# A change to a kernel

A Trainium2 kernel in Tile. Each change is traced through the code before it is run; then its result is given, and at the end why.

## The inputs

From the reference program:

~~~python
D_MODEL = 1024
BATCH = 1
SEQ = 512
DEPTH = 1
DEC_BATCH = 1
DEC_SEQ = 2048
PAST_LEN = 128
D_MIX = D_MODEL
D_A = D_MIX // 2
N_HEADS_A = 4
HEAD_A = D_A // N_HEADS_A
CHUNK_A = 128
D_B = D_MIX - D_A
N_HEADS_B = 4
HEAD_V_B = D_B // N_HEADS_B
D_K_B = D_B // 2
HEAD_K_B = D_K_B // N_HEADS_B
GATE_RANK = 16
GATE_NORMALIZER = 16.0
CHUNK_B = 64
EPS = 1e-6
SPLITS = [D_A, D_A, D_A, D_K_B, D_K_B, D_B, D_B, GATE_RANK, GATE_RANK]
D_IN = sum(SPLITS)
kernel_name = "hybrid_gmlp_gla_bidir_encoder"
_first_inputs = setup_inputs
_narrow_inputs = setup_inputs
_drawn_inputs = setup_inputs
def setup_inputs(seed: int = 0) -> dict:
    key = jax.random.key(seed)
    ks = jax.random.split(key, 16)
    f32 = jnp.float32
    nrm = lambda k, shape, scale: jax.random.normal(k, shape, f32) * scale
    return {
        "x_prompt": nrm(ks[0], (BATCH, SEQ, D_MODEL), 1.0),
        "x_sample": nrm(ks[1], (DEC_BATCH, DEC_SEQ, D_MODEL), 1.0),
        "norm_pre": 1.0 + nrm(ks[2], (DEPTH, D_MODEL), 0.02),
        "w_in": nrm(ks[3], (DEPTH, D_MODEL, D_IN), D_MODEL ** -0.5),
        "w_sp": nrm(ks[4], (DEPTH, N_HEADS_A, CHUNK_A, CHUNK_A), 0.5 * CHUNK_A ** -0.5),
        "b_sp": 1.0 + nrm(ks[5], (DEPTH, N_HEADS_A, CHUNK_A), 0.02),
        "g_v_a": 1.0 + nrm(ks[6], (DEPTH, D_A), 0.02),
        "w_gk_fwd": nrm(ks[7], (DEPTH, GATE_RANK, D_K_B), GATE_RANK ** -0.5),
        "b_gk_fwd": nrm(ks[8], (DEPTH, D_K_B), 0.01),
        "w_gk_bwd": nrm(ks[9], (DEPTH, GATE_RANK, D_K_B), GATE_RANK ** -0.5),
        "b_gk_bwd": nrm(ks[10], (DEPTH, D_K_B), 0.01),
        "g_norm_b": 1.0 + nrm(ks[11], (DEPTH, HEAD_V_B), 0.02),
        "w_out": nrm(ks[12], (DEPTH, D_MIX, D_MODEL), D_MIX ** -0.5),
        "norm_post": 1.0 + nrm(ks[13], (DEPTH, D_MODEL), 0.02),
    }
def setup_inputs(seed=0):
    import zlib
    import numpy as np
    out = dict(_first_inputs(seed))
    spreads = {}
    factors = {'b_sp': 33.92,
     'g_v_a': 63.549,
     'b_gk_fwd': 29.659,
     'b_gk_bwd': 27.66,
     'g_norm_b': 19.428,
     'norm_post': 11.011}
    for name, (base, spread) in spreads.items():
        noise = np.random.default_rng([zlib.crc32(name.encode()), seed]).standard_normal(out[name].shape)
        drawn = base * np.exp(spread * noise) if base else spread * noise
        out[name] = __import__('jax').numpy.asarray(drawn.astype(out[name].dtype))
    for name, factor in factors.items():
        out[name] = (out[name] * factor).astype(out[name].dtype)
    return out
def setup_inputs(seed=0):
    out = dict(_narrow_inputs(seed))
    wider = {'b_sp': 5.27, 'g_v_a': 5.45, 'g_norm_b': 5.3, 'norm_post': 3.1}
    for name, times in wider.items():
        mean = out[name].mean()
        out[name] = (mean + times * (out[name] - mean)).astype(out[name].dtype)
    return out
def setup_inputs(seed=0):
    import zlib
    import numpy as np
    out = dict(_drawn_inputs(seed))
    spreads = {}
    factors = {}
    for name, (base, spread) in spreads.items():
        noise = np.random.default_rng([zlib.crc32(name.encode()), seed]).standard_normal(out[name].shape)
        drawn = base * np.exp(spread * noise) if base else spread * noise
        out[name] = __import__('jax').numpy.asarray(drawn.astype(out[name].dtype))
    for name, factor in factors.items():
        out[name] = (out[name] * factor).astype(out[name].dtype)
    return out
~~~

## The kernel

This version passes the check below.

~~~python
from contextlib import ExitStack
import concourse.bass as bass
import concourse.tile as tile
from concourse import bass_isa, mybir
from concourse._compat import with_exitstack
from concourse.masks import make_identity
F32 = mybir.dt.float32
F32R = mybir.dt.float32r
F16 = mybir.dt.float16
I32 = mybir.dt.int32
AF = mybir.ActivationFunctionType
ALU = mybir.AluOpType
AX = mybir.AxisListType
P = 128
D = 1024
KC = 8
BT = 512
NB = 5
H = 4
DK = 64
EPS = 1e-6
GN = 16.0
COL_U, COL_V, COL_Z, COL_Q, COL_VB, COL_ZB, COL_LR = 0, 512, 1024, 1536, 2048, 2560, 3072
XS = 1024.0
WS = 16384.0
VS = 512.0
@with_exitstack
def tile_hybrid_gmlp_gla(ctx: ExitStack, tc: tile.TileContext, x_prompt, x_sample, norm_pre, w_in,
                         w_sp, b_sp, g_v_a, w_gk_fwd, b_gk_fwd, w_gk_bwd, b_gk_bwd, g_norm_b,
                         w_out, norm_post, y_prompt, y_sample):
    nc = tc.nc
    PSUM = bass.MemoryType.PSUM
    cp = ctx.enter_context(tc.tile_pool(name="const", bufs=1))
    wp = ctx.enter_context(tc.tile_pool(name="wpool", bufs=6))
    hp = ctx.enter_context(tc.tile_pool(name="hpool", bufs=2))
    bp = ctx.enter_context(tc.tile_pool(name="big", bufs=3))
    xp = ctx.enter_context(tc.tile_pool(name="xpool", bufs=2))
    tp = ctx.enter_context(tc.tile_pool(name="temps", bufs=1))
    sp = ctx.enter_context(tc.tile_pool(name="small", bufs=3))
    dp = ctx.enter_context(tc.tile_pool(name="scratch", bufs=1, space=bass.MemoryType.DRAM))
    pj = ctx.enter_context(tc.tile_pool(name="ps_proj", bufs=2, space=PSUM))
    pt = ctx.enter_context(tc.tile_pool(name="ps_tr", bufs=2, space=PSUM))
    psx = ctx.enter_context(tc.tile_pool(name="ps_sc", bufs=1, space=PSUM))
    po = ctx.enter_context(tc.tile_pool(name="ps_out", bufs=2, space=PSUM))
    def xrows(t, n):
        if t < 512:
            return x_prompt[0, t:t + n, :]
        return x_sample[0, t - 512:t - 512 + n, :]
    def yrows(t, n):
        if t < 512:
            return y_prompt[0, t:t + n, :]
        return y_sample[0, t - 512:t - 512 + n, :]
    scr = [dp.tile([P, 4, 5, BT], F32, name=f"scr{b}", tag=f"scr{b}") for b in range(NB)]
    ident = cp.tile([P, P], F32, name="ident")
    make_identity(nc, ident)
    neghalf = cp.tile([P, 4], F32, name="neghalf")
    nc.vector.memset(neghalf, -0.5)
    npre = cp.tile([P, KC], F32, name="npre")
    nc.sync.dma_start(out=npre, in_=norm_pre[0].rearrange("(k p) -> p k", p=P))
    anp = cp.tile([P, KC], F32, name="anp")
    nc.scalar.activation(anp, npre, AF.Abs)
    ones1 = cp.tile([1, P], F32, name="ones1")
    nc.vector.memset(ones1, 1.0)
    early, mains, aux, late = [], [], [], []
    def step(tasks, rev=False):
        for g in list(reversed(tasks) if rev else tasks):
            if next(g, "end") == "end":
                tasks.remove(g)
    def slot(main=None, new=(), first=(), rev=False, bg=0):
        early.extend(first)
        aux.extend(new)
        step(mains)
        step(early)
        step(aux, rev)
        work(bg)
        if main is not None:
            mains.append(main)
            next(main)
        for f in late:
            f()
        late.clear()
    hT = [None] * NB
    def x_square(xt, junk, name):
        ms = sp.tile([P, 1], F32, name=f"xms{name}", tag="xms", bufs=4)
        nc.scalar.activation(junk, xt, AF.Square, accum_out=ms)
        return ms
    def x_scale(ms):
        nc.vector.tensor_scalar(ms, ms, 1.0 / (D * XS * XS), EPS / (XS * XS), op0=ALU.mult, op1=ALU.add)
        nc.gpsimd.tensor_tensor(ms, ms, neghalf[:, 0:1], op=ALU.pow)
        return ms
    def x_split(b, i, xs, xt, ms):
        nc.scalar.activation(xs[:, 0, :], xt, AF.Copy, scale=ms)
        nc.vector.scalar_tensor_tensor(xs[:, 1, :], xt, ms, xs[:, 0, :], op0=ALU.mult, op1=ALU.subtract)
    def x_transpose(b, i, xs):
        for a in range(2):
            nc.sync.dma_start_transpose(out=hT[b][:, :, a, i * P:(i + 1) * P], in_=xs[:, a, :])
    def g_xprep(b, i, brief=False):
        xt = xp.tile([P, D], F32, name=f"x{b}_{i}", tag="x")
        nc.sync.dma_start(out=xt, in_=xrows(b * BT + i * P, P))
        yield
        xs = xp.tile([P, 2, D], F16, name=f"xs{b}_{i}", tag="x")
        ms = x_scale(x_square(xt, xs[:, 0, :], f"{b}_{i}"))
        if not brief:
            yield
        x_split(b, i, xs, xt, ms)
        yield
        if i == 0:
            hT[b] = hp.tile([P, KC, 2, BT], F16, name=f"hT{b}", tag="hT")
        x_transpose(b, i, xs)
    def x0_transpose(i, xt):
        trs = []
        for j in range(2):
            tr = pt.tile([P, 4, P], F32, name=f"xtr{i}_{j}", tag="tr")
            for k in range(4):
                nc.tensor.transpose(tr[:, k, :], xt[:, (4 * j + k) * P:(4 * j + k + 1) * P], ident)
            trs.append(tr)
        return trs
    def x0_hi(i, trs):
        for j in range(2):
            nc.scalar.activation(hT[0][:, 4 * j:4 * j + 4, 0, i * P:(i + 1) * P], trs[j], AF.Copy)
    def x0_lo(i, trs, j):
        nc.vector.tensor_tensor(hT[0][:, 4 * j:4 * j + 4, 1, i * P:(i + 1) * P], trs[j],
                                hT[0][:, 4 * j:4 * j + 4, 0, i * P:(i + 1) * P], op=ALU.subtract)
    def pow2_below(m2, name):
        nc.vector.tensor_scalar(m2, m2, 1e-30, None, op0=ALU.max)
        e = sp.tile([m2.shape[0], 1], F32, name=f"e_{name}", tag=f"s_e{m2.shape[0]}", bufs=2)
        nc.vector.tensor_scalar(e.bitcast(I32), m2.bitcast(I32), 0x7F800000, None, op0=ALU.bitwise_and)
        return e
    def row_bound(mx, name):
        nc.vector.tensor_tensor(mx, mx, anp, op=ALU.mult)
        m1 = sp.tile([P, 1], F32, name=f"m1_{name}", tag="s_m1", bufs=2)
        nc.vector.tensor_reduce(m1, mx, axis=AX.X, op=ALU.max)
        return m1
    def all_max(m1, name):
        m2 = sp.tile([P, 1], F32, name=f"m2_{name}", tag="s_m2", bufs=2)
        nc.gpsimd.partition_all_reduce(m2, m1, channels=P, reduce_op=bass_isa.ReduceOp.max)
        return m2
    def scales(e, name):
        inv = sp.tile([P, 1], F32, name=f"inv_{name}", tag="s_inv", bufs=2)
        nc.vector.reciprocal(inv, e)
        nps = sp.tile([P, KC], F32, name=f"nps_{name}", tag="s_nps", bufs=3)
        nc.vector.tensor_scalar(nps, npre, inv, WS, op0=ALU.mult, op1=ALU.mult)
        ev = cp.tile([P, 1], F32, name=f"ev_{name}")
        nc.vector.tensor_scalar(ev, e, 1.0 / (XS * WS), None, op0=ALU.mult)
        return nps, ev
    w_rows = w_in[0].rearrange("(k p) c -> p k c", p=P)
    def split_k(hi, lo, r, s):
        nc.scalar.activation(hi, r, AF.Copy, scale=s)
        nc.vector.scalar_tensor_tensor(lo, r, s, hi, op0=ALU.mult, op1=ALU.subtract)
    raws, rawt, W, EV, EVH = {}, {}, {}, {}, {}
    def wload(col, name, where, halves=(0, 1)):
        if 0 in halves:
            pool, tag = (wp, "W") if where == "W" else (hp, "hT")
            r = pool.tile([P, KC, 512], F32, name=f"raw_{name}", tag=tag)
            raws[name] = [r[:, k, :] for k in range(KC)]
            rawt[name] = r
        for j in halves:
            nc.sync.dma_start(out=rawt[name][:, 4 * j:4 * j + 4, :], in_=w_rows[:, 4 * j:4 * j + 4, col:col + 512])
    def g_wprep(name):
        mx = sp.tile([P, KC], F32, name=f"mx_{name}", tag="s_mx", bufs=2)
        pool, tag = (pt, "tr") if name == "zb" else (po, "ok")
        junk = pool.tile([P, 512], F32, name=f"absj_{name}", tag=tag)
        for k in range(0, KC, 2):
            nc.scalar.activation(junk, raws[name][k], AF.Abs, accum_out=mx[:, k:k + 1])
            if name == "zb" and k in (0, 4):
                nc.scalar.activation(junk, raws[name][k + 1], AF.Abs, accum_out=mx[:, k + 1:k + 2])
            else:
                nc.vector.tensor_reduce(mx[:, k + 1:k + 2], raws[name][k + 1], axis=AX.X, op=ALU.max,
                                        apply_absolute_value=True)
            yield
        m2 = all_max(row_bound(mx, name), name)
        yield
        nps, EV[name] = scales(pow2_below(m2, name), name)
        EVH[name] = cp.tile([P, 1], F32, name=f"evh_{name}")
        nc.gpsimd.tensor_scalar(EVH[name], EV[name], DK ** -0.5 if name == "qk" else 0.5, None, op0=ALU.mult)
        w = wp.tile([P, KC, 2, 512], F16, name=f"w_{name}", tag="W")
        W[name] = w
        pool_k = () if name == "zb" else (2, 5)
        for k in pool_k:
            nc.gpsimd.tensor_tensor(raws[name][k], raws[name][k], nps[:, k:k + 1].to_broadcast([P, 512]), op=ALU.mult)
        if pool_k:
            yield
        for n, k in enumerate([k for k in range(KC) if k not in pool_k]):
            split_k(w[:, k, 0, :], w[:, k, 1, :], raws[name][k], nps[:, k:k + 1])
            yield
            if pool_k and n % 3 == 2:
                k = pool_k[n // 3]
                nc.scalar.activation(w[:, k, 0, :], raws[name][k], AF.Copy)
                nc.gpsimd.tensor_tensor(w[:, k, 1, :], raws[name][k], w[:, k, 0, :], op=ALU.subtract)
                yield
    background = []
    def work(n):
        for _ in range(n):
            while background and next(background[0], "end") == "end":
                background.pop(0)
    def load_lr():
        raws["lr"] = tp.tile([P, KC, 32], F32, name="raw_lr", tag="ga")
        nc.sync.dma_start(out=raws["lr"], in_=w_rows[:, :, COL_LR:COL_LR + 32])
    def g_wprep_lr():
        r = raws["lr"]
        mx = sp.tile([P, KC], F32, name="mx_lr", tag="s_mx", bufs=2)
        nc.vector.tensor_reduce(mx, r, axis=AX.X, op=ALU.max, apply_absolute_value=True)
        m2 = all_max(row_bound(mx, "lr"), "lr")
        yield
        nps, EV["lr"] = scales(pow2_below(m2, "lr"), "lr")
        w = cp.tile([P, KC, 64], F16, name="w_lr")
        W["lr"] = w
        nc.vector.tensor_tensor(r, r, nps.rearrange("p (k o) -> p k o", o=1).to_broadcast([P, KC, 32]), op=ALU.mult)
        nc.scalar.activation(w[:, :, 0:32], r, AF.Copy)
        nc.vector.tensor_tensor(w[:, :, 32:64], r, w[:, :, 0:32], op=ALU.subtract)
    C = {}
    def load_consts():
        C["wsp_raw"] = tp.tile([P, H, P], F32, name="wsp_raw", tag="pr")
        nc.sync.dma_start(out=C["wsp_raw"], in_=w_sp[0].rearrange("h i j -> i h j"))
        C["gk_raw"] = tp.tile([16, 2, H, DK], F32, name="gk_raw", tag="kt")
        nc.sync.dma_start(out=C["gk_raw"][:, 0], in_=w_gk_fwd[0].rearrange("r (h d) -> r h d", d=DK))
        nc.sync.dma_start(out=C["gk_raw"][:, 1], in_=w_gk_bwd[0].rearrange("r (h d) -> r h d", d=DK))
        bgk = C["bgk"] = cp.tile([P, H], F32, name="bgk")
        nc.sync.dma_start(out=bgk[0:64], in_=b_gk_fwd[0].rearrange("(h p) -> p h", p=DK))
        nc.sync.dma_start(out=bgk[64:128], in_=b_gk_bwd[0].rearrange("(h p) -> p h", p=DK))
        bsp = C["bsp"] = cp.tile([P, H, P], F32, name="bsp")
        nc.sync.dma_start(out=bsp, in_=b_sp[0].partition_broadcast(P))
        gv = C["gv"] = cp.tile([P, H], F32, name="gv")
        nc.sync.dma_start(out=gv, in_=g_v_a[0].rearrange("(h p) -> p h", p=P))
        gnorm = C["gnorm"] = cp.tile([P, 1], F32, name="gnorm")
        nc.sync.dma_start(out=gnorm, in_=g_norm_b[0].rearrange("(p o) -> p o", o=1))
    def g_consts():
        jlec = cp.tile([P, P], F32, name="jlec")
        nc.gpsimd.memset(jlec, 1.0)
        nc.gpsimd.affine_select(out=jlec, in_=jlec, compare_op=ALU.is_ge, fill=0.0, base=0,
                                pattern=[[1, P]], channel_multiplier=-1)
        C["jmask"] = jlec.bitcast(I32).rearrange("p (o c) -> p o c", o=1).to_broadcast([P, H, P])
        C["smask"] = smask = cp.tile([P, 2 * BT], F16, name="smask")
        nc.gpsimd.memset(smask, 1.0)
        nc.gpsimd.memset(smask.rearrange("p (c t) -> p c t", t=P)[:, :, 0:1], 0.0)
        gk_hi = tp.tile([16, 2, H, DK], F32R, name="gk_hi", tag="ob")
        nc.scalar.activation(gk_hi, C["gk_raw"], AF.Copy)
        gk_lo = tp.tile([16, 2, H, DK], F32R, name="gk_lo", tag="S")
        nc.gpsimd.tensor_tensor(gk_lo, C["gk_raw"], gk_hi.bitcast(F32), op=ALU.subtract)
        wgs = tp.tile([P, H, 2, DK], F32, name="wgs", tag="t3")
        nc.gpsimd.memset(wgs, 0.0)
        yield
        for d in range(2):
            for j, part in enumerate((gk_hi, gk_lo, gk_hi)):
                r0 = 64 * d + 16 * j
                nc.sync.dma_start(out=wgs[r0:r0 + 16, :, d, :], in_=part[:, d].bitcast(F32))
        yield
        wg = C["wg"] = cp.tile([P, H, 2, DK], F32R, name="wg")
        nc.vector.tensor_copy(wg, wgs)
    def g_consts_sp():
        m_sp = sp.tile([P, 1], F32, name="m_sp", tag="s_m1", bufs=2)
        nc.vector.tensor_reduce(m_sp, C["wsp_raw"], axis=AX.XY, op=ALU.max, apply_absolute_value=True)
        m2 = all_max(m_sp, "sp")
        yield
        e_sp = pow2_below(m2, "sp")
        s_sp = sp.tile([P, 1], F32, name="s_sp", tag="s_inv", bufs=2)
        nc.vector.reciprocal(s_sp, e_sp)
        nc.vector.tensor_scalar(s_sp, s_sp, WS, None, op0=ALU.mult)
        nc.vector.tensor_scalar(C["gv"], C["gv"], e_sp, 1.0 / (WS * VS), op0=ALU.mult, op1=ALU.mult)
        wtr = pt.tile([P, H, P], F32, name="wtr", tag="tr")
        def mm():
            for h in range(H):
                nc.tensor.transpose(wtr[:, h, :], C["wsp_raw"][:, h, :], ident)
        late.append(mm)
        yield
        wspT = C["wspT"] = cp.tile([P, H, 2, P], F16, name="wspT")
        split_k(wspT[:, :, 0, :], wspT[:, :, 1, :], wtr, s_sp)
    ab = cp.tile([P, 2, 4 * NB, H], F32, name="ab")
    wst = cp.tile([P, 4 * NB, H], F32, name="wst")
    U = cp.tile([P, H, P], F32, name="U")
    def proj_tok(b, i, w, name):
        ps = pj.tile([P, 512], F32, name=name, tag="pj")
        n = 0
        for k in range(KC):
            for a, c in ((0, 0), (0, 1), (1, 0)):
                nc.tensor.matmul(ps, lhsT=hT[b][:, k, a, i * P:(i + 1) * P], rhs=w[:, k, c, :],
                                 start=(n == 0), stop=(n == 3 * KC - 1))
                n += 1
        return ps
    def proj_ch(b, w, col, name):
        ps = pj.tile([P, 512], F32, name=name, tag="pj")
        n = 0
        for k in range(KC):
            for a, c in ((0, 0), (1, 0), (0, 1)):
                nc.tensor.matmul(ps, lhsT=w[:, k, c, col:col + P], rhs=hT[b][:, k, a, :],
                                 start=(n == 0), stop=(n == 3 * KC - 1))
                n += 1
        return ps
    va = [None] * NB
    vb = [None] * NB
    QE = [None] * NB
    KE = [None] * NB
    lrs = [None] * NB
    ev_v = [None, None]
    def v_stats(b, i, ps, tag):
        v = tp.tile([P, 512], F32, name=f"vf{b}_{i}", tag=tag)
        for j in range(2):
            hs = slice(256 * j, 256 * (j + 1))
            nc.scalar.activation(v[:, hs], ps[:, hs], AF.Gelu_apprx_tanh, scale=ev_v[j])
        st = sp.tile([P, 6], F32, name=f"vst{b}_{i}", tag="vst")
        nc.vector.bn_stats(st, v)
        mv = sp.tile([P, 2], F32, name=f"vmv{b}_{i}", tag="vmv", bufs=4)
        nc.vector.bn_aggr(mv, st)
        rs = sp.tile([P, 1], F32, name=f"vrs{b}_{i}", tag="vrs", bufs=4)
        nc.vector.tensor_scalar(rs, mv[:, 1:2], 1.0 / (VS * VS), EPS / (VS * VS), op0=ALU.mult, op1=ALU.add)
        nc.gpsimd.tensor_tensor(rs, rs, neghalf[:, 0:1], op=ALU.pow)
        return v, mv, rs
    def v_split(b, i, v, mv, rs):
        if i == 0:
            va[b] = tp.tile([P, 4, 2, 512], F16, name=f"va{b}", tag="va")
        nc.vector.tensor_scalar(v, v, mv[:, 0:1], rs, op0=ALU.subtract, op1=ALU.mult)
        hi, lo = va[b][:, i, 0, :], va[b][:, i, 1, :]
        nc.scalar.activation(hi, v, AF.Copy)
        nc.gpsimd.tensor_tensor(lo, v, hi, op=ALU.subtract)
    def g_v(b, i):
        ps = proj_tok(b, i, W["v"], f"pv{b}_{i}")
        yield
        v = v_stats(b, i, ps, ("gu", "th")[i % 2])
        yield
        v_split(b, i, *v)
    gus = {}
    def g_u(b, h):
        pu = proj_ch(b, W["u"], h * P, f"pu{b}_{h}")
        yield
        gus[b, h] = tp.tile([P, BT], F32, name=f"gu{b}_{h}", tag=("gu", "gm", "ga", "gs")[h] if b == 0 else "gu")
        nc.scalar.activation(gus[b, h], pu, AF.Gelu_apprx_tanh, scale=EV["u"])
    def g_z(b, h):
        pz = proj_ch(b, W["z"], h * P, f"pz{b}_{h}")
        yield
        th = tp.tile([P, 4, P], F32, name=f"th{b}_{h}", tag="th")
        t = th.rearrange("p c t -> p (c t)")
        nc.scalar.activation(t, pz, AF.Tanh, scale=EVH["z"])
        nc.vector.scalar_tensor_tensor(t, t, 1.0, pz, op0=ALU.add, op1=ALU.mult)
        nc.gpsimd.tensor_tensor(t, t, gus[b, h], op=ALU.mult)
        sv = pt.tile([P, 4, P], F32, name=f"sv{b}_{h}", tag="tr")
        def mm():
            for i in range(4):
                for n, (a, c) in enumerate(((0, 0), (0, 1), (1, 0))):
                    nc.tensor.matmul(sv[:, i, :], lhsT=va[b][:, i, a, h * P:(h + 1) * P], rhs=C["wspT"][:, h, c, :],
                                     start=(n == 0), stop=(n == 2))
        late.append(mm)
        yield
        t3 = tp.tile([P, 4, P], F32, name=f"t3{b}_{h}", tag="t3")
        nc.vector.scalar_tensor_tensor(t3, sv, C["gv"][:, h:h + 1],
                                       C["bsp"][:, h:h + 1, :].to_broadcast([P, 4, P]), op0=ALU.mult, op1=ALU.add)
        nc.vector.scalar_tensor_tensor(t3, th, EVH["z"], t3, op0=ALU.mult, op1=ALU.mult)
        yield
        nc.sync.dma_start(out=scr[b][:, :, 4, h * P:(h + 1) * P], in_=t3)
    def g_zb(b, i):
        ps = proj_tok(b, i, W["zb"], f"pzb{b}_{i}")
        yield
        th = tp.tile([P, BT], F32, name=f"tb{b}_{i}", tag=("t3", "kt")[i % 2])
        nc.scalar.activation(th, ps, AF.Tanh, scale=EVH["zb"])
        nc.vector.scalar_tensor_tensor(th, th, 1.0, ps, op0=ALU.add, op1=ALU.mult)
        yield
        nc.sync.dma_start(out=scr[b][:, i, 2, :], in_=th)
    def g_vb(b, i):
        ps = proj_tok(b, i, W["vb"], f"pvb{b}_{i}")
        yield
        if i == 0:
            vb[b] = bp.tile([P, 4, 512], F32, name=f"vb{b}", tag="big8")
        nc.scalar.activation(vb[b][:, i, :], ps, AF.Copy, scale=EV["vb"])
    def g_qk(b, c):
        ps = proj_ch(b, W["qk"], c * P, f"pqk{b}_{c}")
        yield
        dst = QE[b] if c < 2 else KE[b]
        s = EVH["qk"] if c < 2 else EV["qk"]
        for hh in range(2):
            h = 2 * (c % 2) + hh
            for d in range(2):
                o = dst[64 * d:64 * d + 64, h, :]
                nc.vector.scalar_tensor_tensor(o, ps[64 * hh:64 * hh + 64, :], s[64 * d:64 * d + 64], o,
                                               op0=ALU.mult, op1=ALU.mult)
        yield
        if c == 1:
            for i in range(4):
                nc.sync.dma_start(out=scr[b][:, i, 1, :].rearrange("p (h t) -> p h t", t=P),
                                  in_=QE[b][:, :, i * P:(i + 1) * P])
    def g_lr(b):
        plr = pt.tile([P, 4, 64], F32, name=f"plr{b}", tag="tr")
        def mm():
            for i in range(4):
                for k in range(KC):
                    for a in range(2):
                        n = 64 if a == 0 else 32
                        nc.tensor.matmul(plr[:, i, 0:n], lhsT=hT[b][:, k, a, i * P:(i + 1) * P],
                                         rhs=W["lr"][:, k, 0:n], start=(k == 0 and a == 0),
                                         stop=(k == KC - 1 and a == 1))
        late.append(mm)
        yield
        t = tp.tile([P, 4, 2, 2, 16], F32, name=f"lrt{b}", tag="gm")
        nc.scalar.activation(t.rearrange("p i a d r -> p i (a d r)"), plr, AF.Copy, scale=EV["lr"])
        l = tp.tile([P, 4, 2, 16], F32, name=f"lrl{b}", tag="ga")
        nc.vector.tensor_tensor(l, t[:, :, 0], t[:, :, 1], op=ALU.add)
        sk = tp.tile([P, 4, 2, 4, 16], F32, name=f"lrk{b}", tag="gs")
        nc.gpsimd.memset(sk[:, :, :, 3, :], 0.0)
        nc.vector.tensor_copy(sk[:, :, :, 0, :].bitcast(F32R), l)
        nc.gpsimd.tensor_copy(sk[:, :, :, 1, :], sk[:, :, :, 0, :])
        nc.vector.tensor_tensor(sk[:, :, :, 2, :].bitcast(F32R), l, sk[:, :, :, 0, :], op=ALU.subtract)
        tr = pt.tile([P, 4, P], F32, name=f"lrtr{b}", tag="tr")
        def tr_mm():
            for i in range(4):
                nc.tensor.transpose(tr[:, i, :], sk[:, i].rearrange("p d g r -> p (d g r)"), ident)
        late.append(tr_mm)
        yield
        o = tp.tile([P, 4, P], F32R, name=f"lr{b}", tag="lrs")
        nc.scalar.activation(o[0:64], tr[0:64], AF.Copy)
        nc.vector.tensor_copy(o[64:128, :, ::-1], tr[64:128])
        lrs[b] = o
    def g_gates(b):
        A = QE[b] = bp.tile([P, H, BT], F32, name=f"QE{b}", tag="big8")
        M = KE[b] = bp.tile([P, H, BT], F32, name=f"KE{b}", tag="big8")
        def gate(h):
            ps = pt.tile([P, 512], F32, name=f"pg{b}_{h}", tag="tr")
            def mm():
                nc.tensor.matmul(ps, lhsT=C["wg"][:, h].rearrange("p g d -> p (g d)"),
                                 rhs=lrs[b].rearrange("p c t -> p (c t)"), start=True, stop=True)
            late.append(mm)
            return ps
        def evac(h, ps):
            bias = C["bgk"][:, h:h + 1]
            nc.scalar.activation(A[:, h, :], ps, AF.Abs, bias=bias)
            nc.vector.tensor_scalar(M[:, h, :], ps, bias, 0.0, op0=ALU.add, op1=ALU.min)
        pg = [gate(0), gate(1)]
        yield
        evac(0, pg[0])
        evac(1, pg[1])
        pg = [gate(2), gate(3)]
        yield
        evac(2, pg[0])
        evac(3, pg[1])
        nc.scalar.activation(A, A, AF.Exp, scale=-1.0)
        yield
        nc.scalar.activation(A, A, AF.Ln, bias=1.0)
        yield
        Av = A.rearrange("p h (c t) -> p h c t", t=P)
        Mv = M.rearrange("p h (c t) -> p h c t", t=P)
        for h in (0, 2):
            nc.vector.tensor_tensor(M[:, h:h + 2], A[:, h:h + 2], M[:, h:h + 2], op=ALU.subtract)
            nc.vector.tensor_tensor_scan(A[:, h:h + 2].rearrange("p h t -> p (h t)"), C["smask"],
                                         M[:, h:h + 2].rearrange("p h t -> p (h t)"), 0.0, op0=ALU.mult, op1=ALU.add)
            if h == 0:
                yield
        mid = Av[:, :, :, 63:64]
        for h in (0, 2):
            nc.gpsimd.tensor_tensor(Mv[64:128, h:h + 2], Av[64:128, h:h + 2, :, ::-1],
                                    mid[64:128, h:h + 2].to_broadcast([64, 2, 4, P]), op=ALU.subtract)
        nc.vector.tensor_tensor(Mv[0:64], Av[0:64], mid[0:64].to_broadcast([64, H, 4, P]), op=ALU.subtract)
        abv = ab[:, :, 4 * b:4 * b + 4, :].rearrange("p a c (h o) -> p a h c o", o=1)
        nc.vector.tensor_copy(abv[:, 0], mid)
        nc.vector.tensor_tensor(abv[:, 1], Av[:, :, :, 127:128], mid, op=ALU.subtract)
        yield
        nc.scalar.activation(A, M, AF.Exp, scale=-1.0 / GN)
        nc.scalar.activation(M, M, AF.Exp, scale=1.0 / GN)
        abb = ab[:, :, 4 * b:4 * b + 4, :]
        nc.scalar.activation(abb, abb, AF.Exp, scale=-1.0 / GN)
        g0 = 4 * b + (1 if b < 2 else 0)
        g1 = 4 * b + 4
        nc.vector.tensor_tensor(wst[0:64, g0:g1, :], ab[0:64, 0, g0:g1, :], ab[0:64, 1, g0 - 1:g1 - 1, :],
                                op=ALU.mult)
        if b == 0:
            nc.vector.tensor_tensor(wst[64:128, 0:3, :], ab[64:128, 0, 0:3, :], ab[64:128, 1, 1:4, :], op=ALU.mult)
        if b == NB - 1:
            nc.vector.tensor_tensor(wst[64:128, 4:19, :], ab[64:128, 0, 4:19, :], ab[64:128, 1, 5:20, :],
                                    op=ALU.mult)
    def decay_row(rows, g):
        n = rows.stop - rows.start
        return wst[rows, g, :].rearrange("p (h o) -> p h o", o=1).to_broadcast([n, H, P])
    PE_TR = (3, 18, 19)
    def g_gla(b, i):
        g = 4 * b + i
        first = g in (0, 4)
        f, r = slice(0, 64), slice(64, 128)
        tk = slice(i * P, (i + 1) * P)
        X = psx.tile([P, H, P], F32, name=f"X{g}", tag="X")
        Y = psx.tile([P, H, P], F32, name=f"Y{g}", tag="Y")
        kt = tp.tile([P, H, P], F32, name=f"kt{g}", tag="kt")
        on_pe = g in PE_TR
        tr = pt.tile([P, H, P], F32, name=f"ktr{g}", tag="tr") if on_pe else None
        def k_transpose(q):
            d = slice(32 * q, 32 * q + 32)
            for c in range(4):
                nc.vector.transpose(out=kt[32 * c:32 * c + 32, :, d],
                                    in_=KE[b][d, :, i * P + 32 * c:i * P + 32 * c + 32])
        def mm():
            for h in range(H):
                nc.tensor.matmul(X[:, h, :], lhsT=KE[b][f, h, tk], rhs=QE[b][f, h, tk], start=True, stop=True)
                nc.tensor.matmul(Y[:, h, :], lhsT=KE[b][r, h, tk], rhs=QE[b][r, h, tk], start=True, stop=True)
            if on_pe:
                for h in range(H):
                    nc.tensor.transpose(tr[:, h, :], KE[b][:, h, tk], ident)
        late.append(mm)
        if not on_pe:
            k_transpose(0)
            k_transpose(1)
        yield
        pr = tp.tile([P, H, P], F32, name=f"pr{g}", tag="pr")
        nc.scalar.activation(pr, Y, AF.Copy)
        nc.vector.copy_predicated(pr, C["jmask"], X)
        if on_pe:
            nc.scalar.activation(kt, tr, AF.Copy)
        else:
            k_transpose(2)
            k_transpose(3)
        yield
        S = tp.tile([P, H, P], F32, name=f"S{g}", tag="S")
        if first:
            nc.gpsimd.memset(S[f], 0.0)
        else:
            nc.gpsimd.tensor_tensor(S[f], U[f], decay_row(f, g), op=ALU.mult)
        kv = po.tile([P, H, P], F32, name=f"kv{g}", tag="ok")
        o = po.tile([P, H, P], F32, name=f"o{g}", tag="ok")
        def kv_mm():
            for h in range(H):
                nc.tensor.matmul(kv[:, h, :], lhsT=kt[:, h, :], rhs=vb[b][:, i, h * P:(h + 1) * P],
                                 start=True, stop=True)
            for h in range(H):
                nc.tensor.matmul(o[:, h, :], lhsT=pr[:, h, :], rhs=vb[b][:, i, h * P:(h + 1) * P],
                                 start=True, stop=True)
        late.append(kv_mm)
        yield
        if first:
            nc.vector.tensor_copy(U[f], kv[f])
        else:
            nc.vector.tensor_tensor(U[f], kv[f], S[f], op=ALU.add)
        nc.scalar.activation(S[r], kv[r], AF.Copy)
        ob = tp.tile([P, H, P], F32, name=f"ob{g}", tag="ob")
        nc.scalar.activation(ob, o, AF.Copy)
        yield
        nc.sync.dma_start(out=scr[b][:, i, 3, :], in_=S)
        nc.sync.dma_start(out=scr[b][:, i, 0, :], in_=ob)
    wo = {}
    npost = []
    R3 = {}
    def g_wout(n, half, j):
        r = xp.tile([P, 2, 512], F32, name=f"wor{n}_{half}_{j}", tag="x")
        k0 = 4 * half + 2 * j
        nc.sync.dma_start(out=r, in_=w_out[0].rearrange("(k p) c -> p k c", p=P)[:, k0:k0 + 2, n * 512:(n + 1) * 512])
        yield
        if j == 0:
            wo[n, half] = wp.tile([P, 4, 2, 512], F32R, name=f"wo{n}_{half}", tag="W")
        w = wo[n, half]
        hi, lo = w[:, 2 * j:2 * j + 2, 0, :], w[:, 2 * j:2 * j + 2, 1, :]
        if half == 0:
            nc.scalar.activation(hi, r, AF.Copy)
            nc.vector.tensor_tensor(lo, r, hi.bitcast(F32), op=ALU.subtract)
        else:
            nc.scalar.activation(hi, r, AF.Copy, scale=C["gnorm"])
            nc.vector.scalar_tensor_tensor(lo, r, C["gnorm"], hi.bitcast(F32), op0=ALU.mult, op1=ALU.subtract)
    def g_npost():
        for n in range(2):
            t = tp.tile([P, 512], F32, name=f"npost{n}", tag=("lrs", "gs")[n])
            nc.sync.dma_start(out=t, in_=norm_post[0, n * 512:(n + 1) * 512].partition_broadcast(P))
            npost.append(t)
        yield
    order = [3, 2, 1, 0] + list(range(4 * NB - 1, 3, -1))
    NT = len(order)
    def g_out(t, brief=False):
        g = order[t]
        b, i = g // 4, g % 4
        last = g in (3, 4 * NB - 1)
        if t % 3 == 1:
            L = wp.tile([P, 5, 512], F32, name=f"L{g}", tag="W")
        else:
            L = hp.tile([P, 5, 512], F32, name=f"L{g}", tag="hT")
        nc.sync.dma_start(out=L, in_=scr[b][:, i])
        yield
        if not brief:
            yield
        r = slice(64, 128)
        kvb = L[r, 3, :].rearrange("p (h e) -> p h e", e=P)
        if last:
            nc.vector.tensor_copy(U[r], kvb)
            nc.vector.memset(kvb, 0.0)
        else:
            tmp = tp.tile([P, H, P], F32, name=f"ub{g}", tag="ga")
            nc.vector.tensor_tensor(tmp[r], U[r], decay_row(r, g), op=ALU.mult)
            if g not in (0, 4):
                nc.vector.tensor_tensor(U[r], tmp[r], kvb, op=ALU.add)
            nc.scalar.activation(kvb, tmp[r], AF.Copy)
        ps = po.tile([P, H, P], F32, name=f"oi{g}", tag="ok")
        def mm():
            for h in range(H):
                nc.tensor.matmul(ps[:, h, :], lhsT=L[:, 1, h * P:(h + 1) * P], rhs=L[:, 3, h * P:(h + 1) * P],
                                 start=True, stop=True)
        late.append(mm)
        yield
        o = L[:, 0, :].rearrange("p (h e) -> p h e", e=P)
        nc.vector.tensor_tensor(o, o, ps, op=ALU.add)
        sq = tp.tile([P, H, P], F32, name=f"sq{g}", tag="gm")
        ms = sp.tile([P, H], F32, name=f"oms{g}", tag="oms")
        for h in range(H):
            nc.scalar.activation(sq[:, h, :], o[:, h, :], AF.Square, accum_out=ms[:, h:h + 1])
        if not brief:
            yield
        nc.vector.tensor_scalar(ms, ms, 1.0 / P, EPS, op0=ALU.mult, op1=ALU.add)
        nc.gpsimd.tensor_tensor(ms, ms, neghalf, op=ALU.pow)
        OT = R3["OT"][:, t % 2]
        oa = L[:, 4, :].rearrange("p (k t) -> p k t", t=P)
        nc.scalar.activation(OT[:, 0:4, 0, :], oa, AF.Copy)
        nc.vector.tensor_tensor(OT[:, 0:4, 1, :], oa, OT[:, 0:4, 0, :].bitcast(F32), op=ALU.subtract)
        nc.vector.tensor_scalar(ms, ms, EVH["zb"], None, op0=ALU.mult)
        for h in range(H):
            nc.vector.scalar_tensor_tensor(o[:, h, :], o[:, h, :], ms[:, h:h + 1], L[:, 2, h * P:(h + 1) * P],
                                           op0=ALU.mult, op1=ALU.mult)
        ot = tp.tile([P, H, P], F32, name=f"ot{g}", tag="ot")
        for q in range(4):
            for c in range(4):
                nc.vector.transpose(out=ot[32 * c:32 * c + 32, :, 32 * q:32 * q + 32],
                                    in_=o[32 * q:32 * q + 32, :, 32 * c:32 * c + 32])
        yield
        nc.scalar.activation(OT[:, 4:8, 0, :], ot, AF.Copy)
        nc.gpsimd.tensor_tensor(OT[:, 4:8, 1, :], ot, OT[:, 4:8, 0, :].bitcast(F32), op=ALU.subtract)
    ys = {}
    def g_main(t, n):
        g = order[t]
        OT = R3["OT"][:, t % 2]
        ps = pj.tile([P, 512], F32, name=f"py{g}_{n}", tag="pj")
        parts = 2 if (t, n) == (NT - 1, 1) else 1
        cols = [slice(j * 512 // parts, (j + 1) * 512 // parts) for j in range(parts)]
        pss = [ps, psx.tile([P, 512], F32, name="py_end", tag="X") if parts > 1 else None]
        for cs, bank in zip(cols, pss):
            m = 0
            for k in range(KC):
                w = wo[n, k // 4]
                for a, c in ((0, 0), (0, 1), (1, 0)):
                    nc.tensor.matmul(bank[:, cs], lhsT=OT[:, k, a, :], rhs=w[:, k % 4, c, cs],
                                     start=(m == 0), stop=(m == 3 * KC - 1))
                    m += 1
        if n == 0:
            if t == 0:
                R3["xres"] = tp.tile([P, 2, D], F32, name="xres", tag="va")
            nc.sync.dma_start(out=R3["xres"][:, t % 2, :], in_=xrows(g * P, P))
        yield
        if n == 0:
            ys[g] = (xp.tile([P, D], F32, name=f"y{g}", tag="x"), sp.tile([P, 3], F32, name=f"yms{g}", tag="yms"))
        y, ms = ys[g]
        junk = tp.tile([P, 512], F16, name=f"junk{g}_{n}", tag="gu")
        for j, cs in enumerate(cols):
            nc.scalar.activation(junk[:, cs], pss[j][:, cs], AF.Square, accum_out=ms[:, n + j:n + j + 1])
            nc.vector.tensor_tensor(y[:, n * 512:(n + 1) * 512][:, cs], pss[j][:, cs], npost[n][:, cs], op=ALU.mult)
            if j:
                nc.vector.tensor_tensor(ms[:, 0:1], ms[:, 0:1], ms[:, 1:2], op=ALU.add)
        if n == 0:
            return
        r = sp.tile([P, 1], F32, name=f"yr{g}", tag="yr")
        nc.vector.tensor_tensor(r, ms[:, 0:1], ms[:, parts:parts + 1], op=ALU.add)
        nc.vector.tensor_scalar(r, r, 1.0 / D, EPS, op0=ALU.mult, op1=ALU.add)
        nc.gpsimd.tensor_tensor(r, r, neghalf[:, 0:1], op=ALU.pow)
        if t < NT - 1:
            yield
        for n in range(2):
            cs = slice(n * 512, (n + 1) * 512)
            nc.vector.scalar_tensor_tensor(y[:, cs], y[:, cs], r, R3["xres"][:, t % 2, cs], op0=ALU.mult, op1=ALU.add)
            if t == NT - 1:
                nc.sync.dma_start(out=yrows(g * P, P)[:, cs], in_=y[:, cs])
        if t < NT - 1:
            yield
            nc.sync.dma_start(out=yrows(g * P, P), in_=y)
    ctx.enter_context(tc.manual_schedule())
    hT[0] = hp.tile([P, KC, 2, BT], F16, name="hT0", tag="hT")
    W["v"] = wp.tile([P, KC, 2, 512], F16, name="w_v", tag="W")
    x01 = []
    rawv = []
    def load_v(j):
        r = bp.tile([P, KC, 256], F32, name=f"raw_v{j}", tag="big8")
        for k in (0, 4):
            nc.sync.dma_start(out=r[:, k:k + 4, :], in_=w_rows[:, k:k + 4, COL_V + 256 * j:COL_V + 256 * (j + 1)])
        rawv.append(r)
    def load_x(i):
        xt = xp.tile([P, D], F32, name=f"x0_{i}", tag="x")
        nc.sync.dma_start(out=xt, in_=xrows(i * P, P))
        x01.append(xt)
    load_x(0)
    load_v(0)
    load_x(1)
    x23 = bp.tile([P, 2, D], F32, name="x23", tag="big8")
    nc.sync.dma_start(out=x23, in_=x_prompt[0, 2 * P:4 * P, :].rearrange("(i p) c -> p i c", p=P))
    xs0 = [x01[0], x01[1], x23[:, 0, :], x23[:, 1, :]]
    load_v(1)
    load_lr()
    wload(COL_ZB, "zb", "W", (0,))
    def sq0(i):
        return x_square(xs0[i].rearrange("p (k c) -> p k c", c=P), hT[0][:, :, 0, i * P:(i + 1) * P], f"0_{i}")
    def maxv(j, k, mx):
        nc.vector.tensor_reduce(mx[:, k:k + 4], rawv[j][:, k:k + 4, :], axis=AX.X, op=ALU.max,
                                apply_absolute_value=True)
    pv = [po.tile([P, 512], F32, name="pv0_0", tag="ok"), po.tile([P, 512], F32, name="pv0_1", tag="ok"),
          psx.tile([P, 512], F32, name="pv0_2", tag="X"), psx.tile([P, 512], F32, name="pv0_3", tag="Y")]
    def v0_mm(i, j, k):
        cs = slice(256 * j, 256 * (j + 1))
        for n, (a, c) in enumerate(((0, 0), (0, 1), (1, 0))):
            nc.tensor.matmul(pv[i][:, cs], lhsT=hT[0][:, k, a, i * P:(i + 1) * P], rhs=W["v"][:, k, c, cs],
                             start=(k == 0 and n == 0), stop=(k == KC - 1 and n == 2))
    def v0_split(j, k, nps):
        cs = slice(256 * j, 256 * (j + 1))
        split_k(W["v"][:, k, 0, cs], W["v"][:, k, 1, cs], rawv[j][:, k, :], nps[:, k:k + 1])
    ms0 = x_scale(sq0(0))
    mx = sp.tile([P, KC], F32, name="mx_v0", tag="s_mx", bufs=2)
    maxv(0, 0, mx)
    nc.scalar.activation(xs0[0], xs0[0], AF.Copy, scale=ms0)
    t0 = x0_transpose(0, xs0[0])
    maxv(0, 4, mx)
    x0_hi(0, t0)
    m1 = row_bound(mx, "v0")
    tm = pv[3][0:1, 0:P]
    nc.tensor.transpose(tm, m1, ident)
    x0_lo(0, t0, 0)
    ms1 = sq0(1)
    m2 = sp.tile([1, 1], F32, name="m2_v0", tag="s_m21", bufs=1)
    nc.vector.tensor_reduce(m2, tm, axis=AX.X, op=ALU.max)
    e1 = pow2_below(m2, "v0")
    eb = pv[3][:, 256:257]
    nc.tensor.matmul(eb, lhsT=ones1, rhs=e1, start=True, stop=True)
    x0_lo(0, t0, 1)
    e0 = sp.tile([P, 1], F32, name="e_v0", tag="s_e128", bufs=2)
    nc.vector.tensor_copy(e0, eb)
    nps, ev_v[0] = scales(e0, "v0")
    x_scale(ms1)
    ms2 = sq0(2)
    nc.vector.tensor_scalar(xs0[1], xs0[1], ms1, None, op0=ALU.mult)
    x_scale(ms2)
    for k in range(KC):
        v0_split(0, k, nps)
        v0_mm(0, 0, k)
        if k == 3:
            t1 = x0_transpose(1, xs0[1])
    def x0_split(i, ms):
        xs = xp.tile([P, 2, D], F16, name=f"xs0_{i}", tag="x")
        x_split(0, i, xs, xs0[i], ms)
        x_transpose(0, i, xs)
    x0_split(2, ms2)
    ms3 = sq0(3)
    x0_hi(1, t1)
    x_scale(ms3)
    x0_lo(1, t1, 0)
    x0_lo(1, t1, 1)
    for k in range(KC):
        v0_mm(1, 0, k)
    x0_split(3, ms3)
    wload(COL_ZB, "zb", "W", (1,))
    load_consts()
    wload(COL_VB, "vb", "W")
    mx = sp.tile([P, KC], F32, name="mx_v1", tag="s_mx", bufs=2)
    for k in range(4, KC):
        nc.scalar.activation(W["v"][:, k, 0, 256:512], rawv[1][:, k, :], AF.Abs, accum_out=mx[:, k:k + 1])
    maxv(1, 0, mx)
    m2 = all_max(row_bound(mx, "v1"), "v1")
    nps, ev_v[1] = scales(pow2_below(m2, "v1"), "v1")
    for i in (2, 3):
        for k in range(KC):
            v0_mm(i, 0, k)
    for k in range(KC):
        v0_split(1, k, nps)
    lrw = g_wprep_lr()
    next(lrw)
    background.append(g_wprep("zb"))
    work(4)
    next(lrw, None)
    work(1)
    consts = g_consts()
    next(consts)
    next(consts)
    def v1_mm(i):
        for k in range(KC):
            v0_mm(i, 1, k)
    work(8)
    vst = []
    for i in range(4):
        v1_mm(i)
        if i < 2:
            vst.append(v_stats(0, i, pv[i], ("gu", "th")[i]))
    def g_v0_stats():
        for i in (2, 3):
            vst.append(v_stats(0, i, pv[i], ("S", "ob")[i - 2]))
        yield
    def g_v0_split(i):
        yield
        if i > 1:
            yield
        v_split(0, i, *vst[i])
    b = 0
    aux.extend([consts] + [g_v0_split(i) for i in range(4)])
    early.append(g_lr(b))
    slot()
    wload(COL_Q, "qk", "hT")
    wload(COL_U, "u", "W")
    background.extend(g_wprep(name) for name in ("vb", "qk", "u", "z"))
    slot(g_zb(b, 0), new=[g_v0_stats()], bg=1)
    slot(g_zb(b, 1), first=[g_gates(b)], bg=5)
    slot(g_zb(b, 2), bg=4)
    slot(g_zb(b, 3), bg=4)
    slot(g_vb(b, 0), bg=4)
    slot(g_vb(b, 1), new=[g_consts_sp()], bg=5)
    slot(g_vb(b, 2), bg=6)
    wload(COL_Z, "z", "hT")
    slot(g_vb(b, 3), bg=2)
    slot(g_qk(b, 0), bg=2)
    slot(g_qk(b, 2), bg=3)
    slot(g_qk(b, 1), bg=6)
    slot(g_qk(b, 3), bg=5)
    slot(g_u(b, 0), new=[g_gla(b, 0)], bg=3)
    slot(g_u(b, 1), new=[g_xprep(1, 0)], bg=3)
    slot(g_u(b, 2), new=[g_gla(b, 1)], bg=3)
    slot(g_u(b, 3), new=[g_xprep(1, 1)], bg=4)
    slot(g_z(b, 0), new=[g_gla(b, 2)])
    slot(g_z(b, 1), new=[g_xprep(1, 2)])
    slot(g_z(b, 2), new=[g_gla(b, 3)])
    slot(g_z(b, 3), new=[g_xprep(1, 3, brief=True)])
    for b in range(1, NB):
        units = ([g_v(b, i) for i in range(4)] + [g_zb(b, i) for i in range(4)] + [g_vb(b, i) for i in range(4)]
                 + [g_qk(b, c) for c in (0, 2, 1, 3)] + [f(b, h) for h in range(H) for f in (g_u, g_z)])
        extra = {}
        gates = {0: [g_lr(b)], 4: [g_gates(b)]}
        if b == 1:
            gates = {3: [g_lr(b)], 6: [g_gates(b)]}
        def at(s, *gens):
            extra.setdefault(s, []).extend(gens)
        for i, s in enumerate((16, 18, 20, 22)):
            at(s, g_gla(b, i))
        if b < NB - 1:
            for i, s in enumerate((1, 6, 11, 15)):
                at(s, g_xprep(b + 1, i))
        else:
            for s, (n, half, j) in ((4, (0, 0, 0)), (5, (0, 0, 1)), (8, (0, 1, 0)), (9, (0, 1, 1)),
                                    (22, (1, 0, 0)), (22, (1, 0, 1)), (23, (1, 1, 0)), (23, (1, 1, 1))):
                at(s, g_wout(n, half, j))
            at(14, g_npost())
            at(17, g_out(0))
            at(19, g_out(1))
        for s, u in enumerate(units):
            if b == NB - 1 and s == 17:
                R3["OT"] = wp.tile([P, 2, KC, 2, P], F32R, name="OT", tag="W")
            slot(u, new=extra.get(s, ()), first=gates.get(s, ()))
    for s in range(2 * NT):
        t, n = s // 2, s % 2
        new = []
        if s == 0:
            new = [g_out(2, brief=True), g_out(3)]
        elif n == 0 and t + 3 < NT:
            new = [g_out(t + 3)]
        slot(g_main(t, n), new=new, rev=s > 2)
    for _ in range(4):
        slot()
_INS = ["x_prompt", "x_sample", "norm_pre", "w_in", "w_sp", "b_sp", "g_v_a", "w_gk_fwd", "b_gk_fwd",
        "w_gk_bwd", "b_gk_bwd", "g_norm_b", "w_out", "norm_post"]
_OUTS = [((1, 512, 1024), "float32"), ((1, 2048, 1024), "float32")]
def kernel(**inputs):
    import numpy as _np
    import concourse.bacc as _bacc
    import concourse.tile as _tile
    from concourse import mybir as _mybir
    from concourse.bass_utils import run_bass_kernel_spmd as _run
    nc = _bacc.Bacc("TRN2", target_bir_lowering=False, num_devices=1)
    arrays, args = {}, []
    for name in _INS:
        a = _np.ascontiguousarray(inputs[name])
        arrays[f"in_{name}_dram"] = a
        args.append(nc.dram_tensor(f"in_{name}_dram", a.shape, _mybir.dt.from_np(a.dtype), kind="ExternalInput").ap())
    for i, (shape, dtype) in enumerate(_OUTS):
        dt = _mybir.dt.from_np(_np.dtype(dtype))
        args.append(nc.dram_tensor(f"out_{i}_dram", shape, dt, kind="ExternalOutput").ap())
    with _tile.TileContext(nc) as tc:
        tile_hybrid_gmlp_gla(tc, *args)
    r = _run(nc, [arrays], core_ids=[0])
    got = tuple(r.results[0][f"out_{i}_dram"] for i in range(len(_OUTS)))
    return got
~~~

## The check

Each version is built for the chip and then run in the instruction-level simulator with its race detector on. The run must end, and the outputs must be finite and agree with the reference within bounds. A version can fail by a data race, a semaphore race, a deadlock, NaN or inf, wrong values, a read of memory that it has not written, or a refusal by the build. The simulator fills memory that was never written with NaN and refuses most reads of bytes that still belong to an earlier tile. Tile gives a tile its slot at its first write; tiles of one tag take their slots in the order in which the code first writes them, while other ready work may be reordered; a deadlock over slots is found when the kernel is built.

## Change 1, to the kernel above

~~~diff
--- before.py
+++ after.py
@@ -66,12 +66,15 @@
         for g in list(reversed(tasks) if rev else tasks):
             if next(g, "end") == "end":
                 tasks.remove(g)
-    def slot(main=None, new=(), first=(), rev=False, bg=0):
+    def slot(main=None, new=(), first=(), rev=False, auxfirst=False, bg=0):
         early.extend(first)
         aux.extend(new)
-        step(mains)
+        if auxfirst:
+            step(aux, rev)
+        step(mains, True)
         step(early)
-        step(aux, rev)
+        if not auxfirst:
+            step(aux, rev)
         work(bg)
         if main is not None:
             mains.append(main)
@@ -555,7 +558,9 @@
         yield
     order = [3, 2, 1, 0] + list(range(4 * NB - 1, 3, -1))
     NT = len(order)
-    def g_out(t, brief=False):
+    OT_PE = ()
+    def g_out(t, waits=(2, 1, 1, 1, 1)):
+        waits = iter(waits)
         g = order[t]
         b, i = g // 4, g % 4
         last = g in (3, 4 * NB - 1)
@@ -564,8 +569,7 @@
         else:
             L = hp.tile([P, 5, 512], F32, name=f"L{g}", tag="hT")
         nc.sync.dma_start(out=L, in_=scr[b][:, i])
-        yield
-        if not brief:
+        for _ in range(next(waits)):
             yield
         r = slice(64, 128)
         kvb = L[r, 3, :].rearrange("p (h e) -> p h e", e=P)
@@ -578,39 +582,52 @@
             if g not in (0, 4):
                 nc.vector.tensor_tensor(U[r], tmp[r], kvb, op=ALU.add)
             nc.scalar.activation(kvb, tmp[r], AF.Copy)
+        for _ in range(next(waits)):
+            yield
         ps = po.tile([P, H, P], F32, name=f"oi{g}", tag="ok")
         def mm():
             for h in range(H):
                 nc.tensor.matmul(ps[:, h, :], lhsT=L[:, 1, h * P:(h + 1) * P], rhs=L[:, 3, h * P:(h + 1) * P],
                                  start=True, stop=True)
         late.append(mm)
-        yield
+        for _ in range(next(waits)):
+            yield
         o = L[:, 0, :].rearrange("p (h e) -> p h e", e=P)
         nc.vector.tensor_tensor(o, o, ps, op=ALU.add)
         sq = tp.tile([P, H, P], F32, name=f"sq{g}", tag="gm")
         ms = sp.tile([P, H], F32, name=f"oms{g}", tag="oms")
         for h in range(H):
             nc.scalar.activation(sq[:, h, :], o[:, h, :], AF.Square, accum_out=ms[:, h:h + 1])
-        if not brief:
-            yield
         nc.vector.tensor_scalar(ms, ms, 1.0 / P, EPS, op0=ALU.mult, op1=ALU.add)
         nc.gpsimd.tensor_tensor(ms, ms, neghalf, op=ALU.pow)
+        for _ in range(next(waits)):
+            yield
         OT = R3["OT"][:, t % 2]
         oa = L[:, 4, :].rearrange("p (k t) -> p k t", t=P)
-        nc.scalar.activation(OT[:, 0:4, 0, :], oa, AF.Copy)
-        nc.vector.tensor_tensor(OT[:, 0:4, 1, :], oa, OT[:, 0:4, 0, :].bitcast(F32), op=ALU.subtract)
         nc.vector.tensor_scalar(ms, ms, EVH["zb"], None, op0=ALU.mult)
         for h in range(H):
             nc.vector.scalar_tensor_tensor(o[:, h, :], o[:, h, :], ms[:, h:h + 1], L[:, 2, h * P:(h + 1) * P],
                                            op0=ALU.mult, op1=ALU.mult)
-        ot = tp.tile([P, H, P], F32, name=f"ot{g}", tag="ot")
-        for q in range(4):
-            for c in range(4):
-                nc.vector.transpose(out=ot[32 * c:32 * c + 32, :, 32 * q:32 * q + 32],
-                                    in_=o[32 * q:32 * q + 32, :, 32 * c:32 * c + 32])
-        yield
-        nc.scalar.activation(OT[:, 4:8, 0, :], ot, AF.Copy)
-        nc.gpsimd.tensor_tensor(OT[:, 4:8, 1, :], ot, OT[:, 4:8, 0, :].bitcast(F32), op=ALU.subtract)
+        nc.scalar.activation(OT[:, 0:4, 0, :], oa, AF.Copy)
+        nc.gpsimd.tensor_tensor(OT[:, 0:4, 1, :], oa, OT[:, 0:4, 0, :].bitcast(F32), op=ALU.subtract)
+        if t in OT_PE:
+            ot = pt.tile([P, H, P], F32, name=f"otr{g}", tag="tr")
+            def tr_mm():
+                for h in range(H):
+                    nc.tensor.transpose(ot[:, h, :], o[:, h, :], ident)
+            late.append(tr_mm)
+        else:
+            ot = tp.tile([P, H, P], F32, name=f"ot{g}", tag="ot")
+            for q in range(4):
+                for c in range(4):
+                    nc.vector.transpose(out=ot[32 * c:32 * c + 32, :, 32 * q:32 * q + 32],
+                                        in_=o[32 * q:32 * q + 32, :, 32 * c:32 * c + 32])
+            nc.scalar.activation(OT[:, 4:8, 0, :], ot, AF.Copy)
+        for _ in range(next(waits)):
+            yield
+        if t in OT_PE:
+            nc.scalar.activation(OT[:, 4:8, 0, :], ot, AF.Copy)
+        nc.vector.tensor_tensor(OT[:, 4:8, 1, :], ot, OT[:, 4:8, 0, :].bitcast(F32), op=ALU.subtract)
     ys = {}
     def g_main(t, n):
         g = order[t]
@@ -836,10 +853,14 @@
         t, n = s // 2, s % 2
         new = []
         if s == 0:
-            new = [g_out(2, brief=True), g_out(3)]
-        elif n == 0 and t + 3 < NT:
-            new = [g_out(t + 3)]
-        slot(g_main(t, n), new=new, rev=s > 2)
+            new = [g_out(2, (1, 1, 1, 0, 1)), g_out(3, (1, 1, 1, 1, 1))]
+        elif s == 2:
+            new = [g_out(4, (2, 0, 1, 1, 1))]
+        elif n == 1 and 5 <= t + 4 < NT:
+            new = [g_out(t + 4)]
+        if s == 1:
+            next(aux[-2])
+        slot(g_main(t, n), new=new)
     for _ in range(4):
         slot()
 _INS = ["x_prompt", "x_sample", "norm_pre", "w_in", "w_sp", "b_sp", "g_v_a", "w_gk_fwd", "b_gk_fwd",
~~~

### Trace

1. The diff, in order.
   - `slot`: gains `auxfirst` (default False) and calls `step(mains, True)`, so live main generators run newest first. This touches every tag used in `g_v`, `g_zb`, `g_vb`, `g_qk`, `g_u`, `g_z` and `g_main`.
   - `g_out` signature: `OT_PE = ()`, and five wait counts replace `brief`.
   - `g_out` body: yields move around `U[r]`, the `ok` PSUM tile, `sq`, `ms`, `OT` and `ot`. The low half of `OT[:, 0:4]` moves to gpsimd, and that of `OT[:, 4:8]` to vector. The PE path is dead.
   - Output loop: new launch slots for `g_out`, a `next(aux[-2])` at s=1, and no `rev`.

2. Engine legality. `nc.gpsimd.tensor_tensor(OT[:, 0:4, 1, :], oa, ...)` takes `L` and `OT`, both SBUF. `ot` comes from `tp` (SBUF) because `OT_PE` is empty. No gpsimd operand lies in PSUM, so the rule in the Trainium skill's "PSUM — Partial Sum Buffer" holds. Legal.

3. When is `OT` written relative to its readers? Take T as the slot in block 4, with output slot s at T=24+s.
   - `g_out(0)`: L 17, U 19, ps 20, o 21, OT 22, final 23. `g_main(0,0)` is at 24.
   - `g_out(1)`: 19, 21, 22, 23, 24, 25. Its main is at 26.
   - `g_out(2)`: L 24; `next(aux[-2])` runs the U segment before slot 25; ps 25, o and OT 26, final 27; main 28. The last two entries of `aux` are `g_out(2)` and `g_out(3)`, so index -2 is right.
   - `g_out(3)`: 24, 25, 26, 27, 28, 29; main 30.
   - `g_out(4)`: L at s=2, U and ps s=4, OT s=6, final s=7; main s=8.
   - For t≥5: launch s=2t-7, OT 2t-2, final 2t-1, main 2t; `g_main(t-2,1)` is at 2t-3. For t=19: launch 31, OT 36, final 37, main 38.

   Each half of `OT` is rewritten after its old matmuls and completed before its new ones.

4. Recurrence in `U[r]`: updates fall at 19, 21, before 25, in 25 (g=0 reads only), 28, 29, 31, and so on. The order of t is kept.

5. Scratch reads. `g_out(4)` loads g=19 at T=26. `g_gla(4,3)`, launched at 22, issues its `scr` DMAs in its fifth segment, at 26, and stands earlier in `aux`. `g_z(4,3)` issues its DMA at 26 in the mains step, before aux. All writes precede the load in code, so Tile orders them.

6. `L` slots. Tag `hT` has two: L2 follows the last projection from hT4 (slot 23), L3 follows L0 (last read 22), L5 at s=3 follows L2 (read s=2), L6 at s=5 follows L3 (read s=4), and L8 at s=9 follows L5 (read s=8). Tag `W` has six: four `wo`, `OT` and one L; L4 at s=2 follows L1's last read at s=0, and L7 at s=7 follows L4's at s=6. `ot` is written at 2t-2 and last read at 2t-1. No overlap.

7. PSUM tag `ok`, two slots. At T=20 `g_out(0)` precedes `g_gla(4,1)` in `aux`, so first writes go oi, kv, o. The `o` matmul needs oi's slot, freed by the vector add that `g_out(0)` issues at 21, ahead of the gla reads. That add needs only the oi matmul, already ahead on the PE. The wait resolves. T=22 has the same shape with `g_out(1)` and `g_gla(4,2)`.

8. Newest-first mains with `g_v` and `g_zb`. `g_v` alternates `gu`/`th`: unit 2 writes `gu` three slots after its projection pair began, when unit 0's split is already issued one slot earlier. `g_zb` alternates `t3`/`kt` in the same way. In blocks 1 to 4, `g_u` and `g_z` alternate, so z units are two slots apart: z0's last `th` read is at +2, and z1's write is at +3. These close.

9. Block 0 differs: `slot(g_z(b, 0)...)`, `slot(g_z(b, 1)...)`, `slot(g_z(b, 2)...)` follow one another. Tag `th` lies in `tp`, `bufs=1`. In the call for z1, z0 runs stage 1 and writes th0. In the call for z2, `mains` is [z0, z1]. Does the reversal matter? z1 now runs first:
   - ACT: `nc.scalar.activation(t, pz, AF.Tanh, ...)`, the first write of th1;
   - DVE: `scalar_tensor_tensor(t, t, 1.0, pz, ...)` on th1.

   Only then does z0 run stage 2 on DVE: `scalar_tensor_tensor(t3, th, EVH["z"], t3, ...)`, the last read of th0.

10. Following the waits: th1's first write needs the only `th` slot, which th0 holds until its `t3` multiply on DVE. That multiply is issued on DVE behind th1's add-multiply, which needs th1's tanh on ACT, which needs the slot. With each engine in written order this is a cycle: ACT tanh(th1), slot of th0, DVE read of th0, DVE op on th1, ACT tanh(th1). Before the change z0's stage 2 came first and freed the slot. The "ScalarE/VectorE/GpSimdE queues are strict FIFO" statement in the Trainium skill's "PSUM — Partial Sum Buffer" leaves no overtaking at run time.

11. Could the scheduler place the ready th0 read ahead? The code enters `tc.manual_schedule()` before this part, and the slot structure orders each engine by hand, which points to code order being kept. If ready work were reordered even there, the th0 read could go first and the cycle would vanish. The printed lines do not define the call. The `t3` tag has a milder case: t3 of z1 is written before z0's DMA is issued in code, but that DMA sits on the sync queue and depends on nothing later, so it closes.

12. Output mains reversed: y(t) is written at 2t+1 and stored at 2t+4, with y(t+2) at 2t+5. `xres` is read at 2t+3 and reloaded at 2t+4. No fault.

13. Weighing: the `g_out` rescheduling closes everywhere. The single fault is the inverted use of the one-slot tag `th` in block 0, a cycle under written order that the build would meet. The doubt is whether manual scheduling permits reordering. The forecast is a deadlock over slots.

Verdict before the run: it deadlocks (chance of passing: 30 in 100).

### Result

The version deadlocked.

~~~text
DeadlockException: Deadlock detected!
Tile th0_1_1597 (needed by I-1598, InstActivation from kernel.py::335) is waiting for a slot of tag 'th' of pool 'temps' (bufs=1); all of that tag's slots are held by th0_0_1536.
Tile ktr3_1621 (needed by I-1675, InstMatmult from kernel.py::494) is waiting for a slot of tag 'tr' of pool 'ps_tr' (bufs=2); all of that tag's slots are held by sv0_0_1540, sv0_1_1601.
If the tiles on a line above must be live at the same time, raise bufs= for their tag or give some of them another tag.
  line 884, in kernel: with _tile.TileContext(nc) as tc:
~~~

## Trying a fix

Steps 9 and 10 found it: th0_1_1597, held off by th0_0_1536 in tag th with bufs=1. ktr3_1621 waits behind sv0_0_1540, unread for the same reason. The z2-z3 pair repeats the inversion in block 1's first slot; forward stepping must cover that too.

~~~diff
--- before.py
+++ after.py
@@ -67,10 +67,10 @@
             if next(g, "end") == "end":
                 tasks.remove(g)
-    def slot(main=None, new=(), first=(), rev=False, auxfirst=False, bg=0):
+    def slot(main=None, new=(), first=(), rev=False, auxfirst=False, newest=False, bg=0):
         early.extend(first)
         aux.extend(new)
         if auxfirst:
             step(aux, rev)
-        step(mains, True)
+        step(mains, newest)
         step(early)
         if not auxfirst:
@@ -849,5 +849,5 @@
             if b == NB - 1 and s == 17:
                 R3["OT"] = wp.tile([P, 2, KC, 2, P], F32R, name="OT", tag="W")
-            slot(u, new=extra.get(s, ()), first=gates.get(s, ()))
+            slot(u, new=extra.get(s, ()), first=gates.get(s, ()), newest=b > 1 or s > 1)
     for s in range(2 * NT):
         t, n = s // 2, s % 2
@@ -861,7 +861,7 @@
         if s == 1:
             next(aux[-2])
-        slot(g_main(t, n), new=new)
+        slot(g_main(t, n), new=new, newest=True)
     for _ in range(4):
-        slot()
+        slot(newest=True)
 _INS = ["x_prompt", "x_sample", "norm_pre", "w_in", "w_sp", "b_sp", "g_v_a", "w_gk_fwd", "b_gk_fwd",
         "w_gk_bwd", "b_gk_bwd", "g_norm_b", "w_out", "norm_post"]
~~~

Block 0 and the first two slots of block 1 step mains oldest first, so each th and t3 is released before its successor is written. Afterwards z units lie two slots apart and newest-first order closes. No tile or byte of space is added. The remaining risk is a hidden fault in the moved g_out segments, where tags ok, hT and W are tight; the slot count finds no release that waits behind its need. Chance of passing: 85 in 100.

The patched version passed the check.

The patched version passed but was not run on a chip. The patch cures the fault for the check: each last `th` read is issued before the next `th` write. It gives up newest-first mains in block 0 and in two slots of block 1. This is more order than `th` needs: newest first inverts it only in the block 0 slots that launch `g_z(b, 2)` and `g_z(b, 3)` and in the first slot of block 1. No run tested the block 1 part alone. The `tag="th"` line of `g_z` is another place to mend.

## Why change 1 failed

The deciding rule is that, with each engine in written order, a one-slot tag's last read must be issued before any instruction on the same engine that is, or waits on, the next tile's first write. It comes from the code and from the slot lines of the message. Before the change, the plain `step(mains)` protected these lines: the older unit always ran first, even where `g_z` units followed one another without a gap.

On a chip. The build stops while the instructions are being ordered, so no program exists and nothing reaches a chip.

The trace in hindsight. The verdict of a deadlock was right. Steps 9 and 10 decided it and hold. The slot counts of steps 3 to 7 recount correctly. The trace did not foresee the second line of the message, which follows from the same cycle, nor the same inversion in the first slot of block 1, so step 13 was too narrow in calling the one in block 0 the single fault. Step 11 left open whether ready work could overtake under `tc.manual_schedule()`, resting on a call that the printed lines do not define; the result shows that the last read of the first `th` tile was not taken ahead. Its milder `t3` case was not run separately. The patched version keeps the `g_out` rescheduling of steps 3 to 7 and the output reversal of step 12, and passes.

To carry over. When a change reverses the order in which overlapping pipeline stages are issued, check each tag whose slots can all be held at once, one-slot tags first. With each engine in written order, the last read that frees a slot must still be issued before any same-engine instruction that is, or depends on, the first write that waits for that slot, above all where units follow one another without a gap, and also across the border into the next block.
